# A change to a kernel

A Trainium2 kernel in raw Bass. Each change is traced through the code before it is run; then its result is given, and at the end why.

## The inputs

From the reference program:

~~~python
D_MODEL = 1024
BATCH = 1
SEQ = 1024
DEPTH = 1
DEC_BATCH = 8
DEC_SEQ = 4
PAST_LEN = 1024
PAGE_SIZE = 128
HEAD_DIM = 64
MIX_W = D_MODEL
ATT_W = MIX_W // 2
SB_HEADS = ATT_W // HEAD_DIM
SB_BIAS_INIT = -7.0
CONV_CH = MIX_W - ATT_W
CONV_WIDTH = 31
IN_W = 3 * ATT_W + 2 * CONV_CH
Q_BLOCK = 128
N_EXPERTS = 16
N_EXPERT_GROUPS = 4
EXPERTS_PER_GROUP = N_EXPERTS // N_EXPERT_GROUPS
TOP_K = 2
D_EXPERT = D_MODEL // 2
EPS = 1e-6
kernel_name = 'hymba_stickbreak_conformer_moe_step'
_drawn_inputs = setup_inputs
def setup_inputs(seed: int = 0) -> dict:
    key = jax.random.key(seed)
    ks = jax.random.split(key, 32)
    f32 = jnp.float32
    n_pages = PAST_LEN // PAGE_SIZE
    n_used = DEC_BATCH * n_pages
    n_pool = n_used + n_used // 4
    nrm = lambda k, shape, s: jax.random.normal(k, shape, f32) * s
    page_table = jax.random.permutation(ks[5], n_pool)[:n_used].reshape(DEC_BATCH, n_pages).astype(jnp.int32)
    return {
        'x_prompt': nrm(ks[0], (BATCH, SEQ, D_MODEL), 1.0),
        'x_sample': nrm(ks[1], (DEC_BATCH, DEC_SEQ, D_MODEL), 1.0),
        'cache_k': nrm(ks[2], (DEPTH, n_pool, PAGE_SIZE, SB_HEADS, HEAD_DIM), 1.0),
        'cache_v': nrm(ks[3], (DEPTH, n_pool, PAGE_SIZE, SB_HEADS, HEAD_DIM), 1.0),
        'state_conv': nrm(ks[4], (DEPTH, DEC_BATCH, CONV_WIDTH - 1, CONV_CH), 0.5),
        'page_table': page_table,
        'c_prompt': nrm(ks[6], (BATCH, D_MODEL), 1.0),
        'c_sample': nrm(ks[7], (DEC_BATCH, D_MODEL), 1.0),
        'w_ada': nrm(ks[8], (DEPTH, D_MODEL, 6 * D_MODEL), 0.5 * D_MODEL ** -0.5),
        'b_ada': nrm(ks[9], (DEPTH, 6 * D_MODEL), 0.02),
        'norm_mix': 1.0 + nrm(ks[10], (DEPTH, D_MODEL), 0.05),
        'norm_ffn': 1.0 + nrm(ks[11], (DEPTH, D_MODEL), 0.05),
        'w_in': nrm(ks[12], (DEPTH, D_MODEL, IN_W), D_MODEL ** -0.5),
        'q_norm': 1.0 + nrm(ks[13], (DEPTH, HEAD_DIM), 0.05),
        'k_norm': 1.0 + nrm(ks[14], (DEPTH, HEAD_DIM), 0.05),
        'sb_bias': SB_BIAS_INIT + nrm(ks[25], (DEPTH, SB_HEADS), 0.1),
        'conv_w': nrm(ks[15], (DEPTH, CONV_WIDTH, CONV_CH), CONV_WIDTH ** -0.5),
        'conv_b': nrm(ks[16], (DEPTH, CONV_CH), 0.02),
        'conv_ln_g': 1.0 + nrm(ks[17], (DEPTH, CONV_CH), 0.05),
        'conv_ln_b': nrm(ks[18], (DEPTH, CONV_CH), 0.02),
        'w_out': nrm(ks[19], (DEPTH, MIX_W, D_MODEL), MIX_W ** -0.5),
        'w_router': nrm(ks[20], (D_MODEL, N_EXPERTS), D_MODEL ** -0.5),
        'b_router': nrm(ks[21], (N_EXPERTS,), 0.01),
        'w_gate': nrm(ks[22], (DEPTH, N_EXPERTS, D_MODEL, D_EXPERT), D_MODEL ** -0.5),
        'w_up': nrm(ks[23], (DEPTH, N_EXPERTS, D_MODEL, D_EXPERT), D_MODEL ** -0.5),
        'w_down': nrm(ks[24], (DEPTH, N_EXPERTS, D_EXPERT, D_MODEL), D_EXPERT ** -0.5),
    }
def setup_inputs(seed=0):
    import zlib
    import numpy as np
    out = dict(_drawn_inputs(seed))
    spreads = {}
    factors = {'cache_k': 7.533,
     'cache_v': 5.912,
     'q_norm': 8.0,
     'sb_bias': 6.979,
     'conv_b': 5.156,
     'conv_ln_g': 4.128,
     'conv_ln_b': 8.0}
    for name, (base, spread) in spreads.items():
        noise = np.random.default_rng([zlib.crc32(name.encode()), seed]).standard_normal(out[name].shape)
        drawn = base * np.exp(spread * noise) if base else spread * noise
        out[name] = jnp.asarray(drawn.astype(out[name].dtype))
    for name, factor in factors.items():
        out[name] = (out[name] * factor).astype(out[name].dtype)
    return out
~~~

## The kernel

This version passes the check below. Parts that the changes do not touch are left out, as marked.

~~~python
from contextlib import ExitStack
import concourse.bass as bass
from concourse import mybir
F32 = mybir.dt.float32
BF16 = mybir.dt.bfloat16
I32 = mybir.dt.int32
ALU = mybir.AluOpType
ACT = mybir.ActivationFunctionType
AX_X = mybir.AxisListType.X
P = 128
EPS = 1e-6
NEG = -1.0e30
class Chain:
    def __init__(self, eng, sem):
        self.eng, self.sem, self.n = eng, sem, 0
    def put(self, ins):
        self.n += 1
        ins.then_inc(self.sem, 1)
    def wait(self, back=0):
        if self.n - back > 0:
            self.eng.wait_ge(self.sem, self.n - back)
    def reset(self):
        self.wait()
        self.eng.sem_clear(self.sem)
        self.n = 0
def decoder_step(nc, x_prompt, x_sample, cache_k, cache_v, state_conv, page_table, c_prompt, c_sample,
                 w_ada, b_ada, norm_mix, norm_ffn, w_in, q_norm, k_norm, sb_bias, conv_w, conv_b, conv_ln_g,
                 conv_ln_b, w_out, w_router, b_router, w_gate, w_up, w_down,
                 y_prompt, y_sample, new_k_prompt, new_v_prompt, new_conv_prompt,
                 new_k_sample, new_v_sample, new_conv_sample):
    SEQ, D = x_prompt.shape[1:]
# ... lines 32 to 37 left out
    CW, CC = conv_w.shape[1:]
    TAIL = CW - 1
    E, _, F = w_gate.shape[1:]
    EG = 4
    EPG = E // EG
    KD = D // P
# ... lines 44 to 47 left out
    NCH = CC // P
    NCHUNK = w_in.shape[2] // 512
    NADA = w_ada.shape[2] // D
    UR = P // 2
    MU = (2 * TOK + E * (UR - 1)) // UR
    UNITS_GROUP = (2 * TOK + E // EG * (UR - 1)) // UR
    MP = UNITS_GROUP + UNITS_GROUP % 2
    MT = MP + 4
    MB = MU // 2
    NC = MT + MB
    assert MB <= MP and UR <= NC and TOK // UR + 1 <= NC
    KF = F // P
    assert AW == 512 and CC == 512 and D == 1024 and PAGE == P and NS == 32 and F == 512
# ... lines 61 to 75 left out
    def rows_of(vec, parts, reps=1, width=None, offset=0):
        width = width or vec.shape[-1]
        return bass.AP(vec.tensor, vec.offset + offset, [[0, parts], [0, reps], [1, width]])
    ctx = ExitStack()
    with ctx:
        def sb(name, shape, dt=F32):
            return ctx.enter_context(nc.sbuf_tensor(name, shape, dt))
        def sem(name):
            return ctx.enter_context(nc.semaphore(name))
        big = sb("big", [P, 24576])
        mid = sb("mid", [P, 8192])
        low = sb("low", [P, 9400])
        cvT = sb("cvT", [P, NCH, TOK])
# ... lines 89 to 93 left out
        before = sb("before", [P, P], BF16)
# ... lines 95 to 100 left out
        cw = sb("cw", [P, NCH, 36])
# ... lines 102 to 112 left out
        idx = sb("idx", [P, MT, NIDX], I32)
        w_slot = sb("w_slot", [P, MT])
# ... lines 115 to 120 left out
        pass_exp = sb("pass_exp", [P, 2 * MT], I32)
# ... lines 122 to 137 left out
        NEB = 2
# ... lines 139 to 141 left out
        ex_col = sb("ex_col", [P, NEB], I32)
        eo_col = sb("eo_col", [P, NEB], I32)
        ew_slot = sb("ew_slot", [P, NEB])
# ... lines 145 to 150 left out
        bank = ctx.enter_context(nc.psum_tensor("bank", [P, 8, 512], F32))
# ... lines 152 to 176 left out
        glu_x = low[:, 0:NCH * GX].rearrange("p (c n) -> p c n", c=NCH)
        SX = TAIL + DS
        G0 = NCH * GX
        glu_s = low[:, G0:G0 + NCH * DB * SX].rearrange("p (c b n) -> p c b n", c=NCH, b=DB)
        B0 = G0 + NCH * DB * SX
        NLBUF = 3
        ada_late_sb = low[:, B0:B0 + NLBUF * D].rearrange("p (s n) -> p s n", s=NLBUF)
        modT = low[:, B0 + NLBUF * D:B0 + NLBUF * D + 4 * P].rearrange("p (w c n) -> p w c n", w=2, c=2)
        grow = low[:, B0 + NLBUF * D + 4 * P:B0 + NLBUF * D + 4 * P + AC]
        early_row = low[0:1, B0:B0 + 3 * D]
        ln_a = big[:, 15368:17416].rearrange("p (c n) -> p c n", c=NCH)
        ln_b = big[:, 12288:14336].rearrange("p (c n) -> p c n", c=NCH)
# ... lines 189 to 210 left out
        assert S0 + 1560 + P <= O0
# ... lines 212 to 218 left out
        v_pg = low[:, B0:B0 + NPG * AW].rearrange("p (g n) -> p g n", g=NPG)
# ... lines 220 to 224 left out
        assert 20008 + 2 * P <= O0 and NT * E <= 2 * P
        x1 = low[:, 0:3 * D].rearrange("p (t n) -> p t n", t=3)
        h2 = [low[:, 3 * D:4 * D], low[:, B0 + 3 * D:B0 + 4 * D]]
        mod2 = low[:, B0:B0 + 3 * D].rearrange("p (w n) -> p w n", w=3)
        gffn = h2[1]
        mod2_s = low[:, G0:G0 + 3 * AC].rearrange("p (w n) -> p w n", w=3)
        gffn_s = low[:, G0 + 3 * AC:G0 + 4 * AC]
        assert G0 >= 4 * D and G0 + 4 * AC <= B0 and B0 + 4 * D <= 9400
# ... lines 233 to 249 left out
        r_cmp = small(2 * MT * E)
        r_nt, r_end, r_from = small(E), small(E), small(E)
        r_gu, r_gm, r_half, r_cut, r_shift = small(EG), small(1), small(1), small(1), small(1)
        r_te, r_bu = small(2 * MT), small(MB)
        r_zero, r_ze = small(2, E), small(2)
        r_units = small(1)
        r_au = small(MT)
        r_slot, r_row, r_unit, r_up, r_w = (small(2 * NT) for _ in range(5))
        r_tok, r_far, r_smp, r_t2 = (small(MT) for _ in range(4))
        assert R0[0] <= 8192
# ... lines 260 to 280 left out
        b_unit = early(NBT, NEB)
        b_tok, b_far = early(NEB), early(NEB)
        assert EB0[0] <= 16384
# ... lines 284 to 288 left out
        b_id = early(NBT, 2, NEB, dt=BF16)
        b_at32 = early(NBT, P)
        b_tw = early(NBT, NEB)
# ... lines 292 to 297 left out
        assert EB0[0] <= 17416
        GONE = 32768.0
        at_row = low[:, 4 * D:4 * D + NT * UR].bitcast(BF16).rearrange("p (a n) -> p a n", n=UR)
        T0 = 4 * D + NT * UR
        tile_id = low[:, T0:T0 + NT * 3 * NC].bitcast(BF16).rearrange("p (a w n) -> p a w n", w=3, n=NC)
        T1 = T0 + NT * 3 * NC
        at_row32 = low[:, T1:T1 + 2 * NT * UR].rearrange("p (a n) -> p a n", n=UR)
        tile_w = low[:, T1 + 2 * NT * UR:T1 + 2 * NT * (UR + NC)].rearrange("p (a n) -> p a n", n=NC)
        assert T1 + 2 * NT * (UR + NC) <= 9400
        wts = big[:, :].rearrange("p (s n) -> p s n", s=2)
        wg_sb = wts[:, :, 0:4096].rearrange("p s (k n) -> p s k n", k=KD)
# ... lines 309 to 311 left out
        xe = big[:, 12288:12288 + NEB * D].rearrange("p (s n) -> p s n", s=NEB)
        xeT = big[:, 14336:14336 + NEB * D].rearrange("p (s k n) -> p s k n", s=NEB, k=KD)
        acte = xt[:, :, F:2 * F]
        acteT = cv_flat[:, 0:NEB * F].rearrange("p (s k n) -> p s k n", s=NEB, k=KF)
        ye = cv_flat[:, NEB * F:NEB * F + NEB * D].rearrange("p (s n) -> p s n", s=NEB)
        xg = mid[:, 0:2048].rearrange("p (s n) -> p s n", s=2)
        xgT = mid[:, 2048:4096].rearrange("p (s k n) -> p s k n", s=2, k=KD)
# ... lines 319 to 324 stand in the diff
                 "late_rows mod1_in modT_ps modT_sb qkw_in "
                 "x_sq x_var x_rstd h_ready hT_ps hT_sb mm_chunk sg_done glu_done qk_sq qk_var qk_rstd qk_scaled "
                 "qk_done v_done post_ps glu_sb q_sb k_sb qkT_st conv_st "
                 "qk_mm keep_done sig_done scan_done a_done at_ps at_sb pv_mm o_sb w_attn_in w_conv_in "
                 "kt_ps kt_act qbd_done s_mm s_keep s_sig eq_ready s_scan s_a s_at s_at_sb s_pv s_o_all s_o_ps s_o "
                 "h2T_sb lg_mm "
                 "tok_ready col_ready exp_ready tiles_ready "
                 "xg_ps xgT_sb xgT_hi g_mm u_mm g_sig g_act act_done aT_ps aT_sb y_mm y_done x1_st "
                 "v_in dve_c pool_c").split()
        S = {n: sem(n) for n in names}
        first = ("x_sq x_var x_rstd h_ready hT_ps hT_sb mm_chunk sg_done glu_done qk_sq qk_var qk_rstd qk_scaled "
                 "qk_done v_done post_ps glu_sb q_sb").split()
        third = ("ln_mean ln_cent ln_sq ln_var ln_dv ln_std ln_norm ln_sig ln_done mod2_in mix_mm x1_tmp x1_done "
                 "x2_sq x2_var x2_rstd h2_done h2_ps").split()
        S |= {n: S[m] for n, m in zip(third, first, strict=True)}
        routing = {"z_ready": ("s_scan", DB), "mask_ready": ("s_a", DB), "rank_ready": ("s_at", DB),
                   "part_ready": ("s_keep", 2 * DB), "hot_ready": ("s_at_sb", 2 * DB),
                   "row32_ready": ("s_o_all", DB), "slots_done": ("s_o_ps", DB)}
# ... lines 343 to 350 left out
        N0 = {n: counted.get(m, NT) for n, m in zip(third, first, strict=True)}
        N0 |= {n: n0 for n, (_, n0) in (routing | merging).items()}
        ada_in = [sem(f"ada_in{i}") for i in range(NEARLY)]
        late_in = [sem(f"late_in{i}") for i in range(NLBUF)]
        brow_in = [sem(f"brow_in{i}") for i in range(2)]
        rows_stored = [sem(f"rows_stored{i}") for i in range(2)]
        x_in = [sem(f"x_in{i}") for i in range(2)]
        kv_st = [sem(f"kv_st{i}") for i in range(2)]
        stage_in = [sem(f"stage_in{i}") for i in range(2)]
# ... lines 360 to 370 left out
        e_w_in, E_W0 = ada_in[0:3], 16 + 16 * DB
        EARLY = 16
        x1_st, X1_ST0 = (S["x1_st"], S["qkw_in"], S["mod1_in"]), (16, 0, 32)
        K0 = 16
        w_in_in = [sem(f"w_in_in{i}") for i in range(NCHUNK)] + [S["w_attn_in"], S["w_conv_in"], S["x1_st"]]
        h2_stored = [sem(f"h2_stored{i}") for i in range(2)]
        wg_in = [sem(f"wg_in{i}") for i in range(2)]
        wu_in = [sem(f"wu_in{i}") for i in range(2)]
        wd_in = [sem(f"wd_in{i}") for i in range(2)]
        xg_in = [sem(f"xg_in{i}") for i in range(2)]
        smp_st = [sem(f"smp_st{i}") for i in range(2)]
        grow_in = [sem(f"grow_in{i}") for i in range(2)]
        out_st = [sem(f"out_st{i}") for i in range(2)]
        CHUNKS = (3, 4, 0, 1, 2)
# ... lines 385 to 400 left out
        def settle(eng):
            eng.sem_inc(settled, 1)
# ... lines 403 to 413 left out
        assert NTP == 8 and NPG == 8 and DB == 8 and CYCLES == 2 * DB and KS == 2 * PAGE
# ... lines 415 to 420 left out
        assert all([SUB[3 * c + i][0] for i in range(3)] == [2 * c, 2 * c, 2 * c + 1] for c in range(CYCLES))
# ... lines 422 to 438 left out
        def _(sp):
# ... lines 440 to 445 left out
            def load_bias(w):
                sp.dma_start(brow[:, w % 2, :], bass.AP(b_ada.tensor, w * D, [[AC, 4], [0, NS], [1, AC]]))\
# ... lines 448 to 483 left out
            const(taps_in[0:CW, :], conv_w[0])
            const(taps_in[CW:CW + 1, :], conv_b)
            const(taps_in[CW + 1:CW + 2, :], conv_ln_g)
            const(taps_in[CW + 2:CW + 3, :], conv_ln_b)
# ... lines 488 to 491 left out
            const(bb[:, :], bass.AP(sb_bias.tensor, 0, [[0, P], [1, H]]))
            for j in range(4):
                const(bs[NS * j:NS * (j + 1), :], bass.AP(sb_bias.tensor, 0, [[1, H], [0, DS], [1, 1]]))
            const(pt[:, :], page_table.rearrange("b g -> (b g)").rearrange("(a n) -> a n", a=1))
            const(wr[:, :, :], w_router.rearrange("(k p) e -> p k e", p=P))
            const(br[:, :], bass.AP(b_router.tensor, 0, [[0, P], [1, E]]))
            const(qkw[:, 0, :], bass.AP(q_norm.tensor, 0, [[0, P], [1, HD]]))
            const(qkw[:, 1, :], bass.AP(k_norm.tensor, 0, [[0, P], [1, HD]]))
            assert n_const[0] == 16 * N_CONST
# ... lines 501 to 535 left out
            def store_sample():
# ... lines 537 to 541 left out
                for j in range(4):
                    sp.dma_start(bass.AP(new_conv_sample.tensor, (TAIL - DS) * CC + j * P,
# ... lines 544 to 550 left out
            def pages_of(b):
                return [sp.value_load(pt[0:1, bass.ds(b * NPG + g, 1)], min_val=0, max_val=NPOOL - 1) for g in range(NPG)]
            def load_keys(b, pages):
                for g in range(NPG):
                    sp.wait_ge(S["kt_ps"], 8 * b + g + 1)
                    sp.dma_start(k_pg[g], ck[bass.ds(pages[g], 1), :, :].rearrange("a p n -> (a p) n"))\
                        .then_inc(k_in[g], 16)
            def load_values(b, pages):
                sp.wait_ge(S["s_pv"], b + 1)
                for g in range(NPG):
                    sp.dma_start(v_pg[:, g, :], cv[bass.ds(pages[g], 1), :, :].rearrange("a p n -> (a p) n"))\
                        .then_inc(S["v_in"], 16)
                sp.wait_ge(kv_st[0], 32 * 5)
                sp.dma_start(v_new, vs_out[bass.ds(b * DS, DS), :]).then_inc(S["v_in"], 16)
            for t in range(NT):
# ... lines 566 to 571 left out
                loads = [None if m is None or m + NLBUF >= NLATE * KD else m + NLBUF for m in after]
                if loads[0] is not None:
# ... lines 574 to 583 left out
                for m in loads[1:]:
                    if m is not None:
# ... lines 586 to 628 left out
            for w in range(3):
                base = ((2, 4, 3)[w] - 2) * NS * D
                sp.dma_start(mod2[:, w, :], bass.AP(mods_d.tensor, base, [[0, P], [1, D]])).then_inc(S["mod2_in"], 16)
            sp.dma_start(gffn, bass.AP(norm_ffn.tensor, 0, [[0, P], [1, D]])).then_inc(S["mod2_in"], 16)
            sp.wait_ge(S["ln_sum"], N0["ln_sum"] + 2)
            for w in range(3):
                base = ((2, 4, 3)[w] - 2) * NS * D
                for j in range(4):
                    sp.dma_start(mod2_s[NS * j:NS * (j + 1), w, :],
                                 bass.AP(mods_d.tensor, base + D + AC * j, [[D, DB], [0, DS], [1, AC]]))\
                        .then_inc(S["mod2_in"], 16)
            sp.dma_start(gffn_s, bass.AP(norm_ffn.tensor, 0, [[AC, 4], [0, NS], [1, AC]])).then_inc(S["mod2_in"], 16)
            def load_early_expert(ws):
                for w in ws:
                    sp.dma_start((wg_sb, wu_sb, wd_sb)[w][:, 0, :, :],
                                 (w_gate, w_up, w_down)[w][0, bass.ds(chosen, 1), :, :].rearrange("a (k p) n -> p (a k) n", p=P))\
# ... lines 645 to 663 left out
            sp.dma_start(gate_row[:, 0, :], bass.AP(g2_d.tensor, 0, [[0, P], [1, D]])).then_inc(S["e_grow_in"], 16)
            sp.wait_ge(S["tiles_ready"], 1)
            def pass_experts(held, first, n):
                return [[sp.value_load(held[0:1, bass.ds(2 * (first + d) + x, 1)], min_val=0, max_val=E - 1)
                         for x in range(2)] for d in range(n)]
            def load_w(w_sb, w_d, arrived, new, held):
                for x in range(2):
                    src = w_d[0, bass.ds(new[x], 1), :, :].rearrange("a (k p) n -> p (a k) n", p=P)
                    if held[x] is None:
                        sp.dma_start(w_sb[:, x, :, :], src).then_inc(arrived[x], 16)
                    else:
                        sp.dma_start(w_sb[:, x, :, :], src, cond=new[x] != held[x]).then_inc(arrived[x], 16)
            e0, = pass_experts(zero_exp, 0, 1)
            held = sp.value_load(early_exp[0:1, 0:1], min_val=0, max_val=E - 1)
            for landed in e_w_in:
                sp.wait_ge(landed, E_W0 + 16)
            sp.wait_ge(S["e_gu"], N0["e_gu"] + 2 * NEB)
            load_w(wg_sb, w_gate, wg_in, e0, (held, None))
            load_w(wu_sb, w_up, wu_in, e0, (held, None))
            sp.dma_start(wd_sb[:, 1, :, :], w_down[0, bass.ds(e0[1], 1), :, :].rearrange("a (k p) n -> p (a k) n", p=P))\
                .then_inc(wd_in[1], 16)
            sp.wait_ge(S["tiles_ready"], 2)
            e1, e2 = pass_experts(first_exp, 1, 2)
# ... lines 687 to 708 stand in the diff
                    refill(2 * i + 1 + d, *e[d:d + 3])
            for x in range(2):
                for landed, last in ((wg_in, 48), (wu_in, 32), (wd_in, 32)):
                    sp.wait_ge(landed[x], 32 * pairs_used + last)
                    settle(sp)
        @block.gpsimd
        def _(pool):
# ... lines 716 to 728 left out
            for m in (identf, identb):
                ins = pool.affine_select(out=m[:, :], in_=m[:, :], compare_op=ALU.not_equal, fill=1.0, base=0,
                                         pattern=[[-1, P]], channel_multiplier=1)
                if m is identf:
# ... lines 733 to 739 left out
            for v, base, step in ((ramp_i[:, 0:NC], 0, 1), (ramp_i[:, NC:NC + EG], EG, -1),
# ... lines 741 to 745 left out
                                  (ramp_i[:, NC + EG + E + NCAP + 2 * NT + NG:], MT, 1)):
                pool.iota(v, pattern=[[step, v.shape[1]]], base=base, channel_multiplier=0)
# ... lines 748 to 785 left out
            t_smp = cv_tmp.rearrange("p (c b n) -> p c b n", c=NCH, b=DB)
            def per_channel(k):
                return cw[:, :, k:k + 1].unsqueeze(3).broadcast_to([P, NCH, DB, DS])
            c.put(pool.tensor_tensor(y_smp, glu_s[:, :, :, 0:DS], per_channel(0), ALU.mult))
            for tap in range(1, CW):
                c.put(pool.tensor_tensor(t_smp, glu_s[:, :, :, tap:tap + DS], per_channel(tap), ALU.mult))
# ... lines 792 to 794 left out
            c.put(pool.tensor_tensor(y_smp, y_smp, per_channel(CW), ALU.add))
# ... lines 796 to 816 left out
            def rows_at(col):
                return bass.IndirectOffsetOnAxis(ap=col, axis=0)
            for t in range(NT):
                pool.wait_ge(S["x2_var"], N0["x2_var"] + t + 1)
                pool.tensor_tensor(st[:, 2:3], st[:, 0:1], mhalf[:, 0:1], ALU.pow).then_inc(S["x2_rstd"], 1)
                if t == NBT + 1:
# ... lines 823 to 826 left out
                    for s in range(NEB):
# ... lines 828 to 841 left out
            def gather_x(t, s, cols):
                pool.tensor_copy(x_col[:, s:s + 1], idx[:, bass.ds(t, 1), 0]).then_inc(S["col_ready"], 1)
# ... lines 844 to 847 left out
            def gather_gates(t, s, cols):
                pool.tensor_copy(o_col[:, s, :], idx[:, bass.ds(t, 1), 1:].rearrange("p a n -> p (a n)"))\
# ... lines 850 to 861 left out
            for s in range(NEB):
# ... lines 863 to 869 left out
            pool.wait_ge(S["xg_ps"], 1)
            gather_x(2, 0, 2)
            def step(t, d, others=None):
                pool.wait_ge(S["xg_ps"], t + 2)
                settle(pool)
                gather_x(t + 3, 1 - d, 2 * t + 3)
                pool.wait_ge(S["y_done"], t + 2)
                if others is not None:
                    pool.wait_ge(out_st[1 - d], EARLY + 16 * others)
                    pool.wait_ge(smp_st[1 - d], 16 * others)
                settle(pool)
                add_out(d)
                gather_gates(t + 1, 1 - d, 2 * t + 4)
            pool.wait_ge(S["tiles_ready"], 3)
            pairs_used = pool.value_load(n_pairs[0:1, 0:1], min_val=1, max_val=MP // 2 - 1)
            for s in range(NEB):
                pool.wait_ge(out_st[s], EARLY)
            step(0, 0)
            with pool.Fori(0, MP // 2) as i, pool.If(i < pairs_used):
                step(2 * i + 1, 1, i + 1)
                step(2 * i + 2, 0, i + 1)
# ... lines 891 to 900 left out
        def _(act):
# ... lines 902 to 935 left out
            def evac_taps():
                act.wait_ge(S["st_ps"], 1)
                nc.scalar.activation(cw[:, :, 0:CW + 3],
                                     bank[:, 7, 0:NCH * 64].rearrange("p (k n) -> p k n", k=NCH)[:, :, 0:CW + 3],
# ... lines 940 to 942 left out
            def evac_state(j):
                act.wait_ge(S["st_ps"], j + 2)
                for ch in range(NCH):
                    nc.scalar.activation(
                        glu_s[:, ch, 4 * j:4 * j + 4, 0:TAIL],
                        bank[:, 7, ch * 120:(ch + 1) * 120].rearrange("p (b n) -> p b n", b=4),
                        ACT.Copy).then_inc(S["st_sb"], 1)
            def evac_post(t):
                if t < NTP:
                    act.wait_ge(S["post_ps"], 3 * t + 1)
                    nc.scalar.activation(glu_x[:, :, TAIL + t * P:TAIL + (t + 1) * P],
                                         bank[:, 7, :].rearrange("p (k n) -> p k n", k=NCH), ACT.Copy)\
# ... lines 955 to 966 left out
                else:
                    act.wait_ge(S["post_ps"], 3 * t + 3)
                    nc.scalar.activation(glu_s[:, :, :, TAIL:],
                                         bank[:, 7, 0:P].rearrange("p (c b n) -> p c b n", c=NCH, b=DB),
# ... lines 971 to 1126 left out
            def ln_gate(j):
# ... lines 1128 to 1131 left out
                for ch in range(NCH):
                    nc.scalar.activation(ln_b[:, ch, 0:n], cvT[:, ch, c0:c0 + n], ACT.Sigmoid,
                                         scale=cw[:, ch, CW + 1:CW + 2], bias=cw[:, ch, CW + 2:CW + 3])\
                        .then_inc(S["ln_sig"], 1)
# ... lines 1136 to 1214 left out
            act.wait_ge(S["xg_ps"], 1)
# ... lines 1216 to 1218 left out
            act.wait_ge(S["tiles_ready"], 3)
# ... lines 1220 to 1225 left out
            def step(t, d):
                act.wait_ge(S["xg_ps"], t + 2)
                turned_lo(1 - d)
                turned_act(t, d)
                act.wait_ge(S["g_mm"], t + 2)
                gate_sigmoid(1 - d)
            step(0, 0)
            with act.Fori(0, MP // 2) as i, act.If(i < pairs_used):
                step(2 * i + 1, 1)
                step(2 * i + 2, 0)
# ... lines 1236 to 1243 left out
        def _(pe):
# ... lines 1245 to 1300 left out
            def turn_post(t):
# ... lines 1302 to 1305 left out
                if t < 2:
                    pe.wait_ge(S["st_sb"], 1 + 2 * NCH * t)
                for ch in range(NCH if t < NTP else 1):
                    gated = glu_t[:, s, ch * P:(ch + 1) * P] if t < NTP else smp_glu
                    mm = pe.transpose(bank[:, 7, ch * P:(ch + 1) * P], gated, identf[:, :])
# ... lines 1311 to 1345 left out
            def turn_taps():
                pe.wait_ge(S["const_in"], 16 * N_CONST)
                pe.wait_ge(S["modT_sb"], 2)
                for ch in range(NCH):
                    mm = pe.transpose(bank[:, 7, ch * 64:ch * 64 + CW + 3], taps_in[0:CW + 3, ch * P:(ch + 1) * P],
                                      identf[0:CW + 3, 0:CW + 3])
                mm.then_inc(S["st_ps"], 1)
            def turn_state(j):
                if j == 0:
                    pe.wait_ge(S["glu_sb"], 1)
                else:
                    pe.wait_ge(S["st_sb"], 1 + NCH)
                for ch in range(NCH):
                    mm = pe.transpose(bank[:, 7, ch * 120:(ch + 1) * 120],
                                      state_in[0:120, j, ch * P:(ch + 1) * P], identf[0:120, 0:120])
# ... lines 1361 to 1381 left out
            for t in range(1, NTP):
                s = t % 2
                pe.wait_ge(S["hT_sb"], 2 * t + 2)
                for n, (cc, freed) in enumerate(zip(CHUNKS, ("glu_done", "glu_done", "qk_scaled", "qk_scaled",
# ... lines 1386 to 1406 left out
                    if late_chunk(t, n) is not None:
# ... lines 1408 to 1414 left out
            pe.sem_inc(S["kt_ps"], 8)
            pe.sem_inc(S["s_pv"], 1)
# ... lines 1417 to 1635 left out
            def early_slots():
                pe.wait_ge(S["e_hot"], N0["e_hot"] + 1)
                for t in range(NBT):
                    pe.matmul(bank[:, 7, 128:128 + 2 * NEB].rearrange("p (w n) -> p w n", w=2), b_at[:, t, :], b_id[:, t, :, :],
                              start=(t == 0), stop=(t == NBT - 1))
                pe.wait_ge(S["e_hot32"], N0["e_hot32"] + 1)
                for t in range(NBT):
                    mm = pe.matmul(bank[:, 7, 160:160 + NEB], b_at32[:, t, :], b_tw[:, t, :],
# ... lines 1644 to 1652 left out
            def early_gate_or_up(s, w, k0, k1):
                if w == 0 and k0 == 0:
                    pe.wait_ge(S["e_xsb"], N0["e_xsb"] + 2 * s + 2)
                if w == 1 and s == 1 and k0 == 0:
                    pe.wait_ge(S["h2T_sb"], 2 * NT)
                if k0 == 0:
                    pe.wait_ge(e_w_in[w], E_W0 + 16)
                for k in range(k0, k1):
                    mm = pe.matmul(bank[:, (EG_BANK, EU_BANK)[w][s], :], xeT[:, s, k, :], (wg_sb, wu_sb)[w][:, 0, k, :],
                                   start=(k == 0), stop=(k == KD - 1))
                if k1 == KD:
                    mm.then_inc(S["e_gu"], 1)
            def early_turn_act(s):
                pe.wait_ge(S["e_act"], N0["e_act"] + NEB + s + 1)
# ... lines 1667 to 1713 left out
            early_turn(1)
            router_strips(NTP - 2)
            early_gate_or_up(0, 0, 0, KD // 2)
            row_sum()
# ... lines 1718 to 1732 stand in the diff
            pe.matmul(ranks, identb[:, :], shift_used.rearrange("p t e -> p (t e)"), start=True, stop=False)
            pe.matmul(ranks[:, 0:NBT * E], identb[:, :], shift_gone.rearrange("p t e -> p (t e)"), start=False, stop=False)
            pe.matmul(ranks, before[:, :], r_maskb, start=False, stop=False)
            for t in range(NT):
# ... lines 1737 to 1740 left out
            pe.sem_inc(S["y_mm"], 4)
            def to_slots(out, rows, cols, split):
                for a in range(2 * NT):
                    n = cols(a).shape[-1]
                    for half, c0, c1 in ((slice(0, UR), 0, split), (slice(UR, P), split, n)):
                        mm = pe.matmul(out[half, :, 0:c1 - c0], rows[:, a, :], cols(a)[:, :, c0:c1],
                                       start=(a == 0), stop=(a == 2 * NT - 1))
                mm.then_inc(S["slots_done"], 1)
            early_gate_or_up(1, 1, 0, 6)
            early_turn_act(0)
            early_gate_or_up(1, 1, 6, KD)
# ... lines 1752 to 1758 left out
            early_down(1, 0)
            early_down(1, 1)
            def turn_x(s):
                for k in range(KD):
# ... lines 1763 to 1774 stand in the diff
            def turn_act(s):
                for k in range(KF):
                    mm = pe.transpose(bank[:, 4, k * P:(k + 1) * P], act_t[:, s, k * P:(k + 1) * P], identf[:, :])
                mm.then_inc(S["aT_ps"], 1)
            def down(s, w):
                for k in range(KF):
                    for x in range(2):
                        half = slice(UR * x, UR * (x + 1))
                        mm = pe.matmul(bank[half, 6 + w, :], actT[:, s, k, half], wd_sb[:, x, k, w * 512:(w + 1) * 512],
# ... lines 1784 to 1789 left out
            pe.wait_ge(S["e_asb"], N0["e_asb"] + NEB)
# ... lines 1791 to 1793 left out
            to_slots(bank[:, 3, 0:MT].unsqueeze(1), at_row32, lambda a: tile_w[:, a, :].unsqueeze(1), MT)
            pe.wait_ge(S["hot_ready"], N0["hot_ready"] + 3)
            pe.wait_ge(S["part_ready"], N0["part_ready"] + 1)
            to_slots(bank[:, 2, 0:2 * MT].rearrange("p (w n) -> p w n", w=2), at_row, lambda a: tile_id[:, a, 0:2, :], MT)
            pe.wait_ge(S["xgT_sb"], 1)
            pe.wait_ge(S["xgT_hi"], 1)
            pe.wait_ge(S["e_done"], N0["e_done"] + NEB)
            arrived(wg_in, 16)
# ... lines 1802 to 1808 stand in the diff
                turn_x(1 - d)
                gate_or_up(d, 1, KD // 2, KD)
                pe.wait_ge(S["xgT_sb"], t + 2)
# ... lines 1812 to 1827 stand in the diff
            last = 2 * pairs_used + 1
            arrived(wu_in, 16 * last + 16)
            def last_up(hf, k0, k1):
                f = slice(F // 2 * hf, F // 2 * (hf + 1))
                for k in range(k0, k1):
                    for x in range(2):
                        half = slice(UR * x, UR * (x + 1))
                        mm = pe.matmul(bank[half, LAST_UP[hf], f], xgT[:, 1, k, half], wu_sb[:, x, k, f],
                                       start=(k == 0), stop=(k == KD - 1))
                if k1 == KD:
# ... lines 1838 to 1842 left out
            def last_down(hf, w):
                for k in (2 * hf, 2 * hf + 1):
                    for x in range(2):
                        half = slice(UR * x, UR * (x + 1))
                        mm = pe.matmul(bank[half, 6 + w, :], actT[:, 1, k, half], wd_sb[:, x, k, w * 512:(w + 1) * 512],
# ... lines 1848 to 1866 left out
        def _(dve):
# ... lines 1868 to 1899 left out
            def early_rows(hf):
                half = slice(P * hf, P * hf + P)
                dve.wait_ge(S["ada_used"], 2 * KD * (hf + 1))
                dve.wait_ge(S["grow_sb"], N0["grow_sb"] + 1)
                c.put(V.tensor_copy(mrow[:, 0, half], bank[:, 5 * hf, 0:P]))
                V.scalar_tensor_tensor(mrow[:, 1, half], bank[:, 5 * hf, P:2 * P], 1.0, grow[:, half], ALU.add, ALU.mult)\
# ... lines 1906 to 1913 left out
            def conv_taps(pair, chs, t0, t1):
# ... lines 1915 to 1917 left out
                for tap in range(t0, t1):
                    for ch in chs:
                        out = cvT[:, ch, n0:n0 + 2 * P]
                        src = glu_x[:, ch, n0 + tap:n0 + tap + 2 * P]
                        if tap == 0:
                            c.put(V.tensor_scalar(out, src, cw[:, ch, 0:1], cw[:, ch, CW:CW + 1], ALU.mult, ALU.add))
                        else:
                            c.wait(back=len(chs) - 1)
                            c.put(V.scalar_tensor_tensor(out, src, cw[:, ch, tap:tap + 1], out, ALU.mult, ALU.add))
            LATE_TAP, LATE_FROM = 26, 9
            def conv_part(t, part):
                j = t - 2
                if 0 <= j < NTP - 2:
                    if j == 0 and part == 0:
                        dve.wait_ge(S["st_sb"], 1 + 2 * NCH)
                    chs = (0, 1) if j % 2 == 0 else (2, 3)
                    conv_taps(j // 2, chs, (0, 16, 20, LATE_TAP)[part], (16, 20, LATE_TAP if t == NTP - 1 else CW, CW)[part])
# ... lines 1935 to 2010 left out
            dve.sem_inc(S["qbd_done"], 1)
# ... lines 2012 to 2058 left out
            def conv_tap(tap):
                n0 = SEQ - 2 * P
                for ch in range(NCH):
                    out, x = cvT[:, ch, n0:SEQ], glu_x[:, ch, n0 + tap:SEQ + tap]
                    if tap == 0:
                        c.put(V.tensor_scalar(out, x, cw[:, ch, 0:1], cw[:, ch, CW:CW + 1], ALU.mult, ALU.add))
                    else:
                        c.wait(back=NCH - 1)
                        c.put(V.scalar_tensor_tensor(out, x, cw[:, ch, tap:tap + 1], out, ALU.mult, ALU.add))
            def ln_center(j, in_bank):
# ... lines 2069 to 2071 left out
                V.tensor_tensor(y, y, bank[:, in_bank, 0:n].unsqueeze(1).broadcast_to([P, NCH, n]), ALU.subtract)\
# ... lines 2073 to 2079 left out
            assert TAPS_BY[-1] == CW - 5
            for cy in range(CYCLES):
# ... lines 2082 to 2096 left out
                if LATE_FROM <= cy < LATE_FROM + CW - LATE_TAP:
                    tap = LATE_TAP + cy - LATE_FROM
                    conv_taps(NTP // 2 - 2, (2, 3), tap, tap + 1)
                for tap in range(TAPS_BY[cy], TAPS_BY[cy + 1]):
                    conv_tap(tap)
                if cy == CYCLES - 2:
                    ln_center(0, TURN_BANK["m", 0])
            evac_o_s(DB - 1)
            def ln_swish(j):
# ... lines 2106 to 2113 stand in the diff
                V.tensor_tensor(y, y, ln_b[:, :, 0:n], ALU.mult).then_inc(S["ln_done"], 1)
            def ln_eps(j):
                n, m = LN_BLOCKS[j][0][1], len(LN_BLOCKS[j])
                dve.wait_ge(S["ln_var"], N0["ln_var"] + j + 1)
# ... lines 2118 to 2123 left out
            def ln_scale(j):
# ... lines 2125 to 2127 left out
                V.tensor_tensor(y, y, bank[:, 7, 0:n].unsqueeze(1).broadcast_to([P, NCH, n]), ALU.mult)\
                    .then_inc(S["ln_norm"], 1)
            conv_tap(CW - 5)
            ln_eps(0)
# ... lines 2132 to 2143 stand in the diff
            c.reset()
            c.put(V.tensor_copy(ramp[:, :], ramp_i[:, :]))
            c.put(V.tensor_copy(row_no[:, :], row_no_i[:, :]))
            c.put(V.tensor_scalar(e_parts_i[:, 0, :], row_no_i[:, 0:E], EPG.bit_length() - 1, None, ALU.arith_shift_right))
# ... lines 2148 to 2154 left out
            c.put(V.memset(pass_exp[:, :], E - 1))
# ... lines 2156 to 2255 left out
            def early_places():
                rank = bank[:, 7, 0:NBT * E].rearrange("p (t e) -> p t e", e=E)
                c.put(V.tensor_scalar(b_used, b_top, float(NEB * P), -1.0, ALU.min, ALU.mult))
# ... lines 2259 to 2268 left out
                c.put(V.tensor_scalar(b_taken, b_pos, float(NEB * P), GONE, ALU.is_lt, ALU.mult))
# ... lines 2270 to 2275 left out
                c.put(V.tensor_tensor(b_id[:, :, 1, :], b_unit, col(tile_1[:, 0:NBT], NEB), ALU.mult))
                c.put(V.tensor_tensor(b_tw, b_unit, col(b_we, NEB), ALU.mult))
                c.wait()
                dve.sem_inc(S["e_hot"], 1)
            def early_rows_of_slots():
                dve.wait_ge(S["e_slots"], N0["e_slots"] + 1)
                ids = bank[:, 7, 128:128 + 2 * NEB].rearrange("p (w n) -> p w n", w=2)
                c.put(V.tensor_copy(ew_slot[:, :], bank[:, 7, 160:160 + NEB]))
# ... lines 2284 to 2286 left out
                op(V.tensor_scalar(b_row[:, 0:NEB], b_tok, -float(P), 0.0, ALU.add, ALU.max))
                c.put(V.tensor_copy(ex_col[:, :], b_row[:, 0:NEB]))
# ... lines 2289 to 2291 left out
                dve.sem_inc(S["e_col"], 1)
# ... lines 2293 to 2311 left out
            def early_weigh(s):
                dve.wait_ge(S["e_gu"], N0["e_gu"] + NEB + s + 1)
                dve.wait_ge(S["e_act"], N0["e_act"] + NEB)
                V.scalar_tensor_tensor(acte[:, s, :], bank[:, EU_BANK[s], :], ew_slot[:, s:s + 1], acte[:, s, :],
                                       ALU.mult, ALU.mult).then_inc(S["e_act"], 1)
            def early_combine(s):
                dve.wait_ge(S["e_y"], N0["e_y"] + 2 * s + 2)
                dve.wait_ge(S["e_grow_in"], N0["e_grow_in"] + 16)
                first = 512 * EY_BANK[s]
                V.tensor_tensor(ye[:, s, :], flat[:, first:first + D], gate_row[:, 0, :], ALU.mult).then_inc(S["e_done"], 1)
            merged(0)
            for t in range(NT):
# ... lines 2324 to 2331 left out
                if t == NBT + 1:
                    early_rows_of_slots()
                    ln_swish(2)
                    expert_order()
                for j, at in LN_AT.items():
# ... lines 2337 to 2345 left out
                    if t == at + 2 and j == 1:
                        ln_swish(j)
# ... lines 2348 to 2391 left out
            for j in range(NEB):
# ... lines 2393 to 2430 left out
            c.put(V.tensor_scalar(r_shift, r_cut, -1.0, float(MT), ALU.mult, ALU.add))
# ... lines 2432 to 2444 left out
            V.tensor_copy(zero_exp[:, :], r_ze).then_inc(S["tiles_ready"], 1)
            c.put(V.tensor_tensor(r_row, r_row, off_row[:, :], ALU.add))
            def experts_of(n, held):
                ends = r_cmp[:, 0:2 * n * E].rearrange("p (x t e) -> p x t e", x=2, e=E)
                for x, unit in ((0, r_au), (1, r_bu)):
                    m = min(n, unit.shape[1])
                    c.wait(back=2)
                    c.put(V.tensor_tensor(ends[:, x, 0:m], row(r_end, m, E),
                                          unit[:, 0:m].unsqueeze(2).broadcast_to([P, m, E]), ALU.is_le))
                c.wait()
                m = min(n, MB)
                exps = r_te[:, 0:2 * n].rearrange("p (x t) -> p x t", x=2)
                held = held[:, :].rearrange("p (t x) -> p t x", x=2)
                for x, m in ((0, n), (1, min(n, MB))):
                    c.put(V.tensor_tensor(ends[:, x, 0:m], ends[:, x, 0:m], row(x_step[:, :], m, E), ALU.mult))
                c.wait()
                for x, m in ((0, n), (1, min(n, MB))):
                    c.put(V.tensor_reduce(exps[:, x, 0:m], ends[:, x, 0:m], AX_X, ALU.add))
                c.wait()
                for x, m in ((0, n), (1, min(n, MB))):
                    c.put(V.tensor_scalar(exps[:, x, 0:m], exps[:, x, 0:m], x_first[:, :], None, ALU.add))
                c.wait()
                for x, m in ((0, n), (1, min(n, MB))):
                    c.put(V.tensor_copy(held[:, 0:m, x], exps[:, x, 0:m]))
                c.wait()
# ... lines 2470 to 2478 left out
            dve.sem_inc(S["hot_ready"], 1)
            V.tensor_tensor(tile_id[:, :, 2, :], *by_token(unit_no, NC), ALU.is_equal).then_inc(S["eq_ready"], 1)
            early_weigh(1)
            dve.wait_ge(S["slots_done"], N0["slots_done"] + 1)
# ... lines 2483 to 2487 left out
            dve.sem_inc(S["tok_ready"], 1)
# ... lines 2489 to 2495 left out
            dve.sem_inc(S["hot_ready"], 1)
# ... lines 2497 to 2500 left out
            c.put(V.tensor_scalar(r_au, unit_no[:, 0:MT], r_half, None, ALU.min))
            c.wait()
            experts_of(NFIRST, first_exp)
            dve.sem_inc(S["tiles_ready"], 1)
            op(V.tensor_tensor(tile_id[:, :, 1, :], tile_id[:, :, 2, :],
                               tile_1.unsqueeze(2).broadcast_to([P, 2 * NT, NC]), ALU.mult))
            dve.sem_inc(S["hot_ready"], 1)
            op(V.tensor_scalar(r_te[:, 0:MP // 2 - 1], unit_no[:, 2:MP].rearrange("p (i s) -> p i s", s=2)[:, :, 0], r_cut,
# ... lines 2509 to 2526 stand in the diff
            for half, n in ((slice(0, UR), MT), (slice(UR, P), MB)):
                c.wait(back=1)
                c.put(V.scalar_tensor_tensor(r_tok[half, 0:n], bank[half, 2, MT:MT + n], float(P), r_tok[half, 0:n],
                                             ALU.mult, ALU.add))
# ... lines 2531 to 2544 left out
            c.put(V.tensor_copy(idx[:, :, 2], r_t2))
            c.wait()
            op(V.tensor_scalar(idx[:, :, 3], idx[:, :, 2], DS.bit_length() - 1, None, ALU.arith_shift_right))
            op(V.tensor_copy(r_t2, idx[:, :, 3]))
# ... lines 2549 to 2554 stand in the diff
            c.reset()
            def gate_swish(s):
                V.tensor_tensor(act_t[:, s, :], act_t[:, s, :], bank[:, 2 * s, :], ALU.mult).then_inc(S["g_act"], 1)
            dve.wait_ge(S["g_sig"], 1)
            gate_swish(0)
            def weigh_act(t, d):
# ... lines 2561 to 2563 left out
                w = w_slot[:, bass.ds(t, 1)]
                V.scalar_tensor_tensor(act_t[:, d, :], bank[:, 2 * d + 1, :], w, act_t[:, d, :], ALU.mult, ALU.mult)\
                    .then_inc(S["act_done"], 1)
            def combine(t, d, nth):
                dve.wait_ge(S["y_mm"], 2 * t + 6)
                dve.wait_ge(grow_in[d], 16 * nth)
                V.tensor_tensor(y_t[:, d, :], flat[:, 6 * 512:8 * 512], gate_row[:, d, :], ALU.mult).then_inc(S["y_done"], 1)
            def step(t, d, nth):
                dve.wait_ge(S["xg_ps"], t + 2)
                turned_hi(1 - d)
                weigh_act(t, d)
                dve.wait_ge(S["g_sig"], t + 2)
                gate_swish(1 - d)
                combine(t, d, nth)
            step(0, 0, 1)
            c.reset()
            with dve.Fori(0, MP // 2) as i, dve.If(i < pairs_used):
                step(2 * i + 1, 1, i + 1)
                step(2 * i + 2, 0, i + 2)
# ... lines 2583 to 2585 left out
            for hf in range(2):
                dve.wait_ge(S["u_mm"], last + 1 + hf)
                settle(dve)
                f = slice(F // 2 * hf, F // 2 * (hf + 1))
                V.scalar_tensor_tensor(act_t[:, 1, f], bank[:, LAST_UP[hf], f], w_slot[:, bass.ds(last, 1)], act_t[:, 1, f],
                                       ALU.mult, ALU.mult).then_inc(S["act_done"], 1)
            dve.wait_ge(grow_in[1], 16 * pairs_used + 16)
            for h in range(2):
                half = slice(512 * h, 512 * (h + 1))
                dve.wait_ge(S["y_mm"], 2 * last + 5 + h)
                V.tensor_tensor(y_t[:, 1, half], bank[:, 6 + h, :], gate_row[:, 1, half], ALU.mult).then_inc(S["y_done"], 1)
_INS = ['x_prompt', 'x_sample', 'cache_k', 'cache_v', 'state_conv', 'page_table', 'c_prompt', 'c_sample', 'w_ada',
        'b_ada', 'norm_mix', 'norm_ffn', 'w_in', 'q_norm', 'k_norm', 'sb_bias', 'conv_w', 'conv_b', 'conv_ln_g',
        'conv_ln_b', 'w_out', 'w_router', 'b_router', 'w_gate', 'w_up', 'w_down']
# ... lines 2600 to 2622 left out
~~~

## The check

Each version is built for the chip and then run in the instruction-level simulator with its race detector on. The run must end, and the outputs must be finite and agree with the reference within bounds. A version can fail by a data race, a semaphore race, a deadlock, NaN or inf, wrong values, a read of memory that it has not written, or a refusal by the build. The simulator fills memory that was never written with NaN and refuses most reads of bytes that still belong to an earlier tile. The race detector takes semaphore waits and drains, with what follows from them, as order. Queue order serves between TensorE's matmuls and transposes, except in the row-tile case below; on another engine it does not order a compute instruction's write after an earlier compute instruction's read, whatever the distance. It also counts as data races, when nothing orders them, two engines on one PSUM bank and 32-partition quadrant, reads included; two matmuls from different row tiles of one tiling mode into one bank and quadrant; and two Pool instructions in which different Q7 cores both read or both write the same 16 partitions, the cores being counted from each operand's start partition. A wait on an engine's compute instruction covers its earlier compute instructions. Most reads of SBUF or PSUM bytes last written under another tensor's name are refused, padding included.

## Change 1, to the kernel above

~~~diff
--- before.py
+++ after.py
@@ -319,6 +319,9 @@
         act_t = xt[:, :, 0:F]
         actT = mid[:, 5120:6144].rearrange("p (s k n) -> p s k n", s=2, k=KF)
         y_t = mid[:, 6144:8192].rearrange("p (s n) -> p s n", s=2)
+        SP0 = 9400 - KD * F
+        wg_next = low[:, SP0:].rearrange("p (k n) -> p k n", k=KD)
+        assert SP0 >= 4 * D
         gate_row = low[:, 0:2 * D].rearrange("p (s n) -> p s n", s=2)
         settled = sem("settled")
         names = ("c_in const_in pool_const c_sig c_silu cT_ps cT_sb st_ps st_sb ada_used rows_done late_used "
@@ -687,22 +690,26 @@
             sp.wait_ge(S["e_y"], N0["e_y"] + 2 * NEB)
             sp.dma_start(wd_sb[:, 0, :, :], w_down[0, bass.ds(e0[0], 1), :, :].rearrange("a (k p) n -> p (a k) n", p=P),
                          cond=e0[0] != held).then_inc(wd_in[0], 16)
+            sp.wait_ge(S["slots_done"], N0["slots_done"] + 3)
+            sp.dma_start(wg_next, w_gate[0, bass.ds(e1[1], 1), :, :].rearrange("a (k p) n -> p (a k) n", p=P)).then_inc(wg_in[1], 16)
             sp.wait_ge(S["g_mm"], 1)
             settle(sp)
-            load_w(wg_sb, w_gate, wg_in, e1, e0)
+            sp.dma_start(wg_sb[:, 0, :, :], w_gate[0, bass.ds(e1[0], 1), :, :].rearrange("a (k p) n -> p (a k) n", p=P),
+                         cond=e1[0] != e0[0]).then_inc(wg_in[0], 16)
             sp.wait_ge(S["tiles_ready"], 3)
             pairs_used = sp.value_load(n_pairs[0:1, 0:1], min_val=1, max_val=MP // 2 - 1)
-            def refill(t, now, nxt, then):
+            def refill(t, now, nxt, then, gates=None):
                 sp.wait_ge(S["u_mm"], t + 1)
                 settle(sp)
                 load_w(wu_sb, w_up, wu_in, nxt, now)
                 sp.wait_ge(S["g_mm"], t + 2)
                 settle(sp)
-                load_w(wg_sb, w_gate, wg_in, then, nxt)
+                load_w(wg_sb, w_gate, wg_in, then, gates or nxt)
                 sp.wait_ge(S["y_mm"], 2 * t + 6)
                 settle(sp)
                 load_w(wd_sb, w_down, wd_in, nxt, now)
-            refill(0, e0, e1, e2)
+            refill(0, e0, e1, e2, (e1[0], e0[1]))
+            sp.wait_ge(S["tiles_ready"], 4)
             with sp.Fori(0, MP // 2) as i, sp.If(i < pairs_used):
                 e = pass_experts(pass_exp, 2 * i + 1, 4)
                 for d in range(2):
@@ -1718,15 +1725,15 @@
             route(NTP - 1)
             router_sum(NTP - 2)
             early_gate_or_up(0, 0, KD // 2, KD)
-            early_gate_or_up(1, 0, 0, 3)
+            early_gate_or_up(1, 0, 0, 1)
             route(NTP)
             router_strips(NTP - 1)
-            early_gate_or_up(1, 0, 3, 4)
+            early_gate_or_up(1, 0, 1, 4)
             router_sum(NTP - 1)
             router_strips(NTP)
-            early_gate_or_up(1, 0, 4, 5)
+            early_gate_or_up(1, 0, 4, 7)
             router_sum(NTP)
-            early_gate_or_up(1, 0, 5, KD)
+            early_gate_or_up(1, 0, 7, KD)
             early_gate_or_up(0, 1, 0, KD)
             pe.wait_ge(S["mask_ready"], N0["mask_ready"] + 2)
             ranks = bank[:, 0, 0:(NT + 1) * E]
@@ -1763,12 +1770,13 @@
                     mm = pe.transpose(bank[:, 4 + k // 4, (k % 4) * P:(k % 4 + 1) * P],
                                       xg[:, s, k * P:(k + 1) * P], identf[:, :])
                 mm.then_inc(S["xg_ps"], 1)
-            def gate_or_up(s, w, k0, k1):
+            def gate_or_up(s, w, k0, k1, held=None):
                 w_sb = (wg_sb, wu_sb)[w]
+                held = held or (w_sb[:, 0, :, :], w_sb[:, 1, :, :])
                 for k in range(k0, k1):
                     for x in range(2):
                         half = slice(UR * x, UR * (x + 1))
-                        mm = pe.matmul(bank[half, 2 * s + w, :], xgT[:, s, k, half], w_sb[:, x, k, :],
+                        mm = pe.matmul(bank[half, 2 * s + w, :], xgT[:, s, k, half], held[x][:, k, :],
                                        start=(k == 0), stop=(k == KD - 1))
                 if k1 == KD:
                     mm.then_inc(S[("g_mm", "u_mm")[w]], 1)
@@ -1802,7 +1810,7 @@
             gate_or_up(0, 0, 0, KD)
             pe.wait_ge(S["tiles_ready"], 3)
             pairs_used = pe.value_load(n_pairs[0:1, 0:1], min_val=1, max_val=MP // 2 - 1)
-            def step(t, d, nth):
+            def step(t, d, nth, gates=None):
                 arrived(wu_in, 16 * t + 16)
                 gate_or_up(d, 1, 0, KD // 2)
                 pe.wait_ge(xg_in[1 - d], EARLY + 16 * nth + 16 * d)
@@ -1812,16 +1820,16 @@
                 pe.wait_ge(S["xgT_hi"], t + 2)
                 pe.wait_ge(S["act_done"], t + 1)
                 arrived(wg_in, 16 * t + 32)
-                gate_or_up(1 - d, 0, 0, KD // 2)
+                gate_or_up(1 - d, 0, 0, KD // 2, gates)
                 pe.wait_ge(S["act_done"], t + 2)
                 turn_act(d)
-                gate_or_up(1 - d, 0, KD // 2, KD)
+                gate_or_up(1 - d, 0, KD // 2, KD, gates)
                 pe.wait_ge(S["aT_sb"], t + 1)
                 pe.wait_ge(S["y_done"], t + 1)
                 arrived(wd_in, 16 * t + 16)
                 down(d, 0)
                 down(d, 1)
-            step(0, 0, 1)
+            step(0, 0, 1, (wg_sb[:, 0, :, :], wg_next))
             with pe.Fori(0, MP // 2) as i, pe.If(i < pairs_used):
                 step(2 * i + 1, 1, i + 1)
                 step(2 * i + 2, 0, i + 2)
@@ -2106,8 +2114,8 @@
                 c0, n = LN_COLS[j]
                 y = cvT[:, :, c0:c0 + n]
                 dve.wait_ge(S["ln_norm"], N0["ln_norm"] + j + 1)
-                dve.wait_ge(S["ln_sig"], N0["ln_sig"] + NCH * (j + 1))
                 for ch in range(NCH):
+                    dve.wait_ge(S["ln_sig"], N0["ln_sig"] + NCH * j + ch + 1)
                     c.put(V.tensor_scalar(cvT[:, ch, c0:c0 + n], cvT[:, ch, c0:c0 + n], cw[:, ch, CW + 1:CW + 2],
                                           cw[:, ch, CW + 2:CW + 3], ALU.mult, ALU.add))
                 c.wait()
@@ -2132,12 +2140,11 @@
             ln_diag(0)
             conv_tap(CW - 4)
             ln_scale(0)
+            ln_swish(0)
             dve.wait_ge(S["mod2_in"], N0["mod2_in"] + 16 * 17)
             for m2, g in ((mod2, gffn), (mod2_s, gffn_s)):
                 c.put(V.scalar_tensor_tensor(m2[:, 1, :], m2[:, 1, :], 1.0, g, ALU.add, ALU.mult))
-            conv_tap(CW - 3)
-            ln_swish(0)
-            for tap in range(CW - 2, CW):
+            for tap in range(CW - 3, CW):
                 conv_tap(tap)
             c.wait()
             dve.sem_inc(S["conv_done"], 1)
@@ -2509,18 +2516,17 @@
                                None, ALU.is_lt))
             op(V.tensor_reduce(r_half, r_te[:, 0:MP // 2 - 1], AX_X, ALU.add))
             op(V.tensor_copy(n_pairs[:, :], r_half))
-            experts_of(MT, pass_exp)
             dve.sem_inc(S["tiles_ready"], 1)
-            for j in range(NEB):
-                early_combine(j)
             def turned_hi(s):
                 V.tensor_copy(xgT[:, s, 4:8, :], bank[:, 5, :].rearrange("p (k n) -> p k n", k=4))\
                     .then_inc(S["xgT_hi"], 1)
+            for j in range(NEB):
+                early_combine(j)
+            dve.wait_ge(S["xg_ps"], 1)
+            turned_hi(0)
             dve.wait_ge(S["slots_done"], N0["slots_done"] + 2)
             c.put(V.tensor_copy(w_slot[0:UR, :], bank[0:UR, 3, 0:MT]))
             c.put(V.tensor_copy(w_slot[UR:, 0:MB], bank[UR:, 3, 0:MB]))
-            dve.wait_ge(S["xg_ps"], 1)
-            turned_hi(0)
             dve.wait_ge(S["slots_done"], N0["slots_done"] + 3)
             for half, n in ((slice(0, UR), MT), (slice(UR, P), MB)):
                 c.put(V.tensor_copy(r_tok[half, 0:n], bank[half, 2, 0:n]))
@@ -2549,6 +2555,8 @@
             op(V.scalar_tensor_tensor(r_t2, r_t2, 1.0, r_smp, ALU.add, ALU.mult))
             op(V.tensor_copy(idx[:, :, 3], r_t2))
             dve.sem_inc(S["tok_ready"], 1)
+            experts_of(MT, pass_exp)
+            dve.sem_inc(S["tiles_ready"], 1)
             pairs_used = dve.value_load(n_pairs[0:1, 0:1], min_val=1, max_val=MP // 2 - 1)
             dve.sem_inc(S["act_done"], 1)
             dve.sem_inc(S["y_done"], 1)
~~~

### Trace

1. Hunks in order.
 - Setup: SP0 = 9400 − 8·512 = 5304; `wg_next = low[:, 5304:9400]`, shape [128, 8, 512], fp32.
 - SP: a new wait on `slots_done` +3, then an unconditional load of e1[1]'s gate weights into `wg_next`, adding 16 to `wg_in[1]`. After `g_mm` 1 only slot 0 is loaded. `refill(0)` takes `gates`; a `tiles_ready` 4 wait comes before the loop.
 - PE: `early_gate_or_up(1, 0, ...)` is split 0-1-4-7-8.
 - PE: `gate_or_up` takes `held`; `step` takes `gates`; `step(0, 0, 1, (wg_sb[:, 0], wg_next))`.
 - DVE: `ln_swish` waits per channel; `ln_swish(0)` moves ahead of the mod2 work and `conv_tap(CW - 3)`.
 - DVE: `experts_of(MT, pass_exp)` moves after `tok_ready` and gets its own `tiles_ready` increment; `turned_hi(0)` moves ahead of the `w_slot` copies.

2. Space and aliasing of `wg_next`. With NT = 9 and UR = 64, TOK is 1056, so MU = 48, MP = 36, MT = 40, MB = 24 and NC = 64. Then `at_row` is 4096..4672, `tile_id` 4672..6400, `at_row32` 6400..7552 and `tile_w` 7552..8704. `wg_next` covers most of `tile_id` and all of the latter two. Can the DMA overwrite them before PE reads them? The printed `to_slots` calls on `tile_w` and on `tile_id[:, a, 0:2, :]` precede the third `slots_done` increment. Matmuls complete in program order, as the Trainium skill's TensorE page states, so SP's wait for +3 covers PE's reads.

3. DVE touches the same bytes: `tile_id[:, :, 1, :]` is computed from `tile_id[:, :, 2, :]` just before the third `hot_ready` increment. PE waits on `hot_ready` +3 before its last `to_slots`, and so SP's wait follows that read also. Columns 8704..9400 are the tail of `h2[1]`, which also overlaps `tile_w` (8376..8704); the store of `h2[1]` had to finish before `tile_w` could be written. The wait for that lies in lines left out. `gate_row` ends at 2048, and nothing printed uses 5304..9400 later.

4. Semaphore counts on `wg_in`, by hand. Slot 1: e0[1] gives 16, `wg_next` 32, e2[1] 48. Slot 0: e0[0], e1[0] and e2[0] give the same totals. PE asks for 16 before `gate_or_up(0, 0, 0, KD)`, for 16·0 + 32 in step 0 and for 48 in the first loop step. The totals fit. The final SP wait of 32·pairs + 48 fits too.

5. Are the first two increments of `wg_in[1]` ordered with PE's wait for 16? SP issues `load_w(wg_sb, w_gate, wg_in, e0, (held, None))`, so `wg_sb[:, 1]` is loaded with `.then_inc(arrived[x], 16)`. It then issues the up and down loads and waits on `tiles_ready` 2, `e_y` + 2·NEB and, newly, `slots_done` +3. Next it issues `wg_next` with `.then_inc(wg_in[1], 16)`. None of those SP waits names `wg_in[1]`.

6. Could one of them imply that the first load has landed? `tiles_ready` comes from DVE's routing arithmetic. `e_y` comes from the early down products, whose weights arrive on `e_w_in`. `slots_done` +3 comes from PE's last `to_slots`, and PE's own `arrived(wg_in, 16)` stands after it, behind the `xgT_sb`, `xgT_hi` and `e_done` waits. Before the change the second increment stood behind `sp.wait_ge(S["g_mm"], 1)`, which PE raises only after that `arrived`. That order is lost for `wg_next`. PE lines 1791 to 1793 are left out, but the printed `arrived(wg_in, 16)` is the wait for this load.

7. Consequence. Two 2 MiB DMAs can be in flight on one semaphore while PE waits for 16. The Trainium skill's DMA page says that each of up to 16 engines posts its own +1, that completion is not FIFO per issuing engine, and that two in-flight DMAs on one semaphore let such a wait pass before the first has landed. For example, 10 increments from e0[1] and 6 from `wg_next` meet 16 while parts of `wg_sb[:, 1]` are not there. So the wait can be met by different increments. Both DMAs being issued from SP does not order their increments. The unlucky timing would also expose a data race on `wg_sb[:, 1]`, but the semaphore fault is its cause.

8. `refill(0)`: slot 1 of `wg_sb` still holds e0[1] and slot 0 holds e1[0]; `gates` is `(e1[0], e0[1])`, compared with e2. The condition is right, and its DMAs follow `g_mm` 2, which PE raises after reading at count 32. This step adds no second fault.

9. `tiles_ready`: 1 is `zero_exp`, 2 `first_exp`, 3 `n_pairs`, 4 `pass_exp`. The printed reads behind 3 use `n_pairs`; SP's loop, which reads `pass_exp`, follows 4. e1 and e2 come from `first_exp`. The moved `experts_of` runs before DVE's `act_done` and `y_done` increments, so the step-0 writers of `actT` and `y_t` follow it. Where `small()` starts is left out.

10. `turned_hi(0)` needs `xg_ps` 1; PE's `xgT_hi` wait stands after its last `to_slots`, and the DVE increments which that `to_slots` needs are made earlier. No cycle forms. SP's `slots_done` wait has the e0 loads and `gate_row` already issued ahead of it.

11. `ln_swish`: channel ch waits for `NCH * j + ch + 1`, exactly ACT's increment for the sigmoid that read that channel; the multiply by `ln_b` follows channel 3's wait. `ln_swish(0)` after `ln_scale(0)` works on block 0 while the later `conv_tap` calls write the last 256 prompt columns. The PE pieces 0-1, 1-4, 4-7 and 7-8 cover all eight k once, with start at 0 and the increment at 8.

12. Weighing: layout, counts and the moved DVE work close on printed lines. What remains is `wg_in[1]` taking a second DMA's increments before PE's wait for 16 is known to be satisfied by the first. It is an ordering fault independent of data, met at the first gate product, with a data race on `wg_sb[:, 1]` only as its result. The forecast is a semaphore race.

Verdict before the run: it fails with a semaphore race (chance of passing: 14 in 100).

### Result

The version failed with a semaphore race.

~~~text
SemaphoreRace: SP (I-803) increments semaphore 216:wg_in1 from 16 to 32 and is not ordered after PE (I-6960)'s wait for it >= 16, which can be met by SP (I-755) (incremented it to 16) and also by this update: on hardware the wait may pass after either.
~~~

## Trying a fix

Steps 5 to 7 found this. I-803 is the `wg_next` DMA, raising `wg_in[1]` (216:wg_in1) from 16 to 32; I-755 is e0[1]'s load; I-6960 follows `arrived(wg_in, 16)`. A wait on SP for the first 16 orders the second increment after the counted one.

~~~diff
--- before.py
+++ after.py
@@ -692,4 +692,5 @@
                          cond=e0[0] != held).then_inc(wd_in[0], 16)
             sp.wait_ge(S["slots_done"], N0["slots_done"] + 3)
+            sp.wait_ge(wg_in[1], 16)
             sp.dma_start(wg_next, w_gate[0, bass.ds(e1[1], 1), :, :].rearrange("a (k p) n -> p (a k) n", p=P)).then_inc(wg_in[1], 16)
             sp.wait_ge(S["g_mm"], 1)
~~~

The `wg_next` DMA now starts only after all 16 increments of e0[1]'s load, so it cannot help meet PE's wait for 16. Totals stay 16, 32, 48. SP has already issued the load it waits for, so no cycle forms. The later increment follows `g_mm` 2. What remains is a hidden race on the left-out start of `small()` or on the tail of `h2[1]`; a pass is likelier. Chance of passing: 77 in 100.

The patched version passed the check.

The run confirms that the wait on `wg_in[1]` closes the reported fault and that no other check fails; it was simulated, not run on a chip. The patch cures the fault. It gives up the overlap of the `wg_next` load with e0[1]'s gate load, since one may start only when the other has landed. A semaphore of its own for `wg_next`, awaited by PE before the gate product in `step(0, ...)`, would be another way to mend it; the later counts awaited on `wg_in[1]` would then have to be 16 lower, unless the missing 16 is added to `wg_in[1]` in another way.

## Why change 1 failed

The race detector's rule decides: for a wait for at least a count, an increment that it did not count, but that could help to meet it in place of those that it counted, must be ordered after the wait, or after the increments that it counted. Before the change `sp.wait_ge(S["g_mm"], 1)` gave the first order, as PE raises `g_mm` only after `arrived(wg_in, 16)`; the patched version has the second.

A chip could be harmed: PE could read `wg_sb[:, 1]` before it has landed.

The trace in hindsight. The forecast was right, and by the right cause. Step 6 decided it: it tested the SP waits that now stand between the two loads and found that none follows PE's `arrived(wg_in, 16)`, while the old place stood behind `g_mm` 1. The counts of steps 4 and 5 agree with the message.

Steps 3, 9, 10 and 11 rest partly on left-out lines: the wait behind `h2[1]`, the place of `r_cmp`, who raises `part_ready`, the columns of LN block 0. The patched version keeps those parts unchanged and passed, which settles those doubts for the simulator only. Step 7's race on `wg_sb[:, 1]` is a consequence that the message does not report; in the patched version the wait for 16 can be met only by the first load, because the second is issued after that load's full count.

To carry over. When a prefetch is moved ahead of a wait, check whether that wait also kept its semaphore's next increment behind the consumer's earlier wait on the same semaphore; if it did, and nothing else orders that increment after the consumer's wait or after the increments which that wait counts, restore one of the two orders, for example by letting the issuing engine wait for the first DMA's full count before it issues the second, or give the second DMA its own semaphore.
